# A change to a kernel

A Trainium2 kernel in Tile. Each change is traced through the code before it is run; then its result is given, and at the end why.

## The inputs

From the reference program:

~~~python
D_MODEL = 2048
BATCH = 1
SEQ = 256
DEPTH = 1
HEAD_DIM = 128
N_FOX = 6
N_SB = 6
N_MEM = 4
N_MEM_TOK = 256
D_FF = 5632
CONV_W = 3
BLOCK_Q = 128
N_BRANCH = 3
EPS = 1e-6
FOX_W = N_FOX * HEAD_DIM
SB_W = N_SB * HEAD_DIM
MEM_W = N_MEM * HEAD_DIM
IN_COLS = 3 * FOX_W + N_FOX + 3 * SB_W + MEM_W + N_BRANCH * D_MODEL
kernel_name = 'fox_stickbreak_memory_gated_hybrid'
_drawn_inputs = setup_inputs
def setup_inputs(seed: int = 0) -> dict:
    key = jax.random.key(seed)
    ks = jax.random.split(key, 24)
    f32 = jnp.float32
    nrm = lambda k, shape, fan_in: jax.random.normal(k, shape, f32) * (fan_in ** -0.5)
    gain = lambda k, shape: 1.0 + 0.05 * jax.random.normal(k, shape, f32)
    x = jax.random.normal(ks[0], (BATCH, SEQ, D_MODEL), f32)
    mem = jax.random.normal(ks[1], (BATCH, N_MEM_TOK, D_MODEL), f32)
    b_forget = (jnp.linspace(1.0, 6.0, N_FOX, dtype=f32)[None, :]
                + 0.1 * jax.random.normal(ks[4], (DEPTH, N_FOX), f32))
    return {
        'x': x,
        'mem': mem,
        'g_mix': gain(ks[2], (DEPTH, D_MODEL)),
        'w_in': nrm(ks[3], (DEPTH, D_MODEL, IN_COLS), D_MODEL),
        'b_forget': b_forget,
        'g_q_fox': gain(ks[5], (DEPTH, HEAD_DIM)),
        'g_k_fox': gain(ks[6], (DEPTH, HEAD_DIM)),
        'g_mem': gain(ks[7], (DEPTH, D_MODEL)),
        'w_mem_kv': nrm(ks[8], (DEPTH, D_MODEL, 2 * MEM_W), D_MODEL),
        'g_q_mem': gain(ks[9], (DEPTH, HEAD_DIM)),
        'g_k_mem': gain(ks[10], (DEPTH, HEAD_DIM)),
        'w_br_fox': nrm(ks[11], (DEPTH, FOX_W, D_MODEL), FOX_W),
        'w_br_sb': nrm(ks[12], (DEPTH, SB_W, D_MODEL), SB_W),
        'w_br_mem': nrm(ks[13], (DEPTH, MEM_W, D_MODEL), MEM_W),
        'b_gate': 0.01 * jax.random.normal(ks[14], (DEPTH, N_BRANCH, D_MODEL), f32),
        'w_out': nrm(ks[15], (DEPTH, D_MODEL, D_MODEL), D_MODEL),
        'g_ffn': gain(ks[16], (DEPTH, D_MODEL)),
        'w_up': nrm(ks[17], (DEPTH, D_MODEL, 2 * D_FF), D_MODEL),
        'conv_w': nrm(ks[18], (DEPTH, CONV_W, 2 * D_FF), CONV_W),
        'conv_b': 0.01 * jax.random.normal(ks[19], (DEPTH, 2 * D_FF), f32),
        'w_down': nrm(ks[20], (DEPTH, D_FF, D_MODEL), D_FF),
    }
def setup_inputs(seed=0):
    import zlib
    import numpy as np
    out = dict(_drawn_inputs(seed))
    spreads = {}
    factors = {'g_q_fox': 6.513,
     'g_k_fox': 7.273,
     'g_mem': 8.0,
     'g_q_mem': 8.0,
     'g_k_mem': 8.0,
     'b_gate': 8.0,
     'conv_b': 29.339,
     'g_ffn': 5.923}
    for name, (base, spread) in spreads.items():
        noise = np.random.default_rng([zlib.crc32(name.encode()), seed]).standard_normal(out[name].shape)
        drawn = base * np.exp(spread * noise) if base else spread * noise
        out[name] = __import__('jax').numpy.asarray(drawn.astype(out[name].dtype))
    for name, factor in factors.items():
        out[name] = (out[name] * factor).astype(out[name].dtype)
    return out
~~~

## The kernel

This version passes the check below.

~~~python
from collections import deque
from contextlib import ExitStack
import concourse.bass as bass
import concourse.tile as tile
from concourse import mybir
from concourse.masks import make_identity
from concourse._compat import with_exitstack
F32 = mybir.dt.float32
F32R = mybir.dt.float32r
AF = mybir.ActivationFunctionType
ALU = mybir.AluOpType
AX = mybir.AxisListType
P = 128
S = 256
NT = S // P
D = 2048
KT = D // P
HD = 128
N_FOX, N_SB, N_MEM = 6, 6, 4
FOX_W, SB_W, MEM_W = N_FOX * HD, N_SB * HD, N_MEM * HD
D_FF = 5632
FT = D_FF // P
EPS = 1e-6
SCALE = HD ** -0.5
NEG = -3.0e38
C_LOGIT = 3 * FOX_W
C_SB = C_LOGIT + N_FOX
C_MQ = C_SB + 3 * SB_W
C_GATE = C_MQ + MEM_W
PIECE = 1024
WBUFS = 4
SBUFS = 3
BLOCKS = 15
WINDOW = 2
@with_exitstack
def hybrid_block(
    ctx: ExitStack,
    tc: tile.TileContext,
    x: bass.AP,
    mem: bass.AP,
    g_mix: bass.AP,
    w_in: bass.AP,
    b_forget: bass.AP,
    g_q_fox: bass.AP,
    g_k_fox: bass.AP,
    g_mem: bass.AP,
    w_mem_kv: bass.AP,
    g_q_mem: bass.AP,
    g_k_mem: bass.AP,
    w_br_fox: bass.AP,
    w_br_sb: bass.AP,
    w_br_mem: bass.AP,
    b_gate: bass.AP,
    w_out: bass.AP,
    g_ffn: bass.AP,
    w_up: bass.AP,
    conv_w: bass.AP,
    conv_b: bass.AP,
    w_down: bass.AP,
    out: bass.AP,
):
    nc = tc.nc
    nc.scalar.preload_act_table_set("natural_log_exp_and_others")
    cst = ctx.enter_context(tc.tile_pool(name="cst", bufs=1))
    wp = ctx.enter_context(tc.tile_pool(name="wp", bufs=WBUFS))
    xt_pool = ctx.enter_context(tc.tile_pool(name="xt_pool", bufs=1))
    sm = ctx.enter_context(tc.tile_pool(name="sm", bufs=4))
    pp = ctx.enter_context(tc.tile_pool(name="pp", bufs=8, space=bass.MemoryType.PSUM))
    def bank(name):
        return pp.tile([P, 512], F32, tag="bank", name=name)
    waiting, active = deque(), []
    def later(gen):
        waiting.append(gen)
    def tick():
        while waiting and len(active) < WINDOW:
            active.append([waiting.popleft(), 0])
        for a in list(active):
            if a[1] > 0:
                a[1] -= 1
                continue
            try:
                a[1] = next(a[0]) or 0
            except StopIteration:
                active.remove(a)
    issued = set()
    def until(*names):
        while not issued.issuperset(names):
            yield
    def finish():
        while waiting or active:
            tick()
    def piece(src, a, n, name):
        raw = wp.tile([P, PIECE], F32, tag="raw", name=f"raw_{name}")
        hi = wp.tile([P, PIECE], F32R, tag="hi", bufs=SBUFS, name=f"hi_{name}")
        lo = wp.tile([P, PIECE], F32R, tag="lo", bufs=SBUFS, name=f"lo_{name}")
        m = a * n
        nc.sync.dma_start(raw[:, :m].rearrange("p (a n) -> p a n", a=a), src)
        nc.scalar.copy(hi[:, :m], raw[:, :m])
        nc.vector.tensor_tensor(lo[:, :m], raw[:, :m], hi[:, :m].bitcast(F32), ALU.subtract)
        return (
            hi[:, :m].rearrange("p (a n) -> p a n", a=a),
            lo[:, :m].rearrange("p (a n) -> p a n", a=a),
        )
    def product(x_of, w, nk, n0, n, name, before=None, first_step=2):
        ps = [bank(f"{name}_{t}") for t in range(NT)]
        wv = w.rearrange("(k p) n -> p k n", p=P)
        k = 0
        while k < nk:
            a = min(first_step if k < 2 else 2, nk - k)
            wh, wl = piece(wv[:, k : k + a, n0 : n0 + n], a, n, f"{name}_{k}")
            if before is not None:
                before(k)
            for j in range(a):
                first, last = k + j == 0, k + j == nk - 1
                xk = x_of(k + j)
                for t in range(NT):
                    xh = xk[:, t * P : (t + 1) * P]
                    xl = xk[:, S + t * P : S + (t + 1) * P]
                    o = ps[t][:, :n]
                    nc.tensor.matmul(o, lhsT=xh, rhs=wh[:, j, :], start=first, stop=False)
                    nc.tensor.matmul(o, lhsT=xl, rhs=wh[:, j, :], start=False, stop=False)
                    nc.tensor.matmul(o, lhsT=xh, rhs=wl[:, j, :], start=False, stop=last)
            tick()
            k += a
        return ps
    def split_to(dst, src, g=None):
        if g is None:
            nc.scalar.copy(dst[:, :S], src)
            nc.vector.tensor_tensor(dst[:, S:], src, dst[:, :S].bitcast(F32), ALU.subtract)
        else:
            nc.scalar.activation(dst[:, :S], src, AF.Copy, scale=g)
            nc.vector.scalar_tensor_tensor(
                dst[:, S:], src, g, dst[:, :S].bitcast(F32), ALU.mult, ALU.subtract
            )
    def transposed(dst, src, g, k, name):
        ps = bank(f"{name}_{k}")
        for j in range(2):
            for t in range(NT):
                nc.tensor.transpose(
                    ps[:, j * S + t * P : j * S + (t + 1) * P], src[:, t, (k + j) * P : (k + j + 1) * P], ident
                )
        for j in range(2):
            split_to(dst[:, k + j, :], ps[:, j * S : (j + 1) * S], g(k + j))
    ident = cst.tile([P, P], F32, name="ident")
    make_identity(nc, ident)
    xres = cst.tile([P, NT, D], F32, name="xres")
    xv = x[0].rearrange("(t p) d -> p t d", p=P)
    mv = mem[0].rearrange("(t p) d -> p t d", p=P)
    memres = xt_pool.tile([P, NT, D], F32, tag="xt", name="memres")
    def load_rows(q, srcs, name):
        n = sum(r for _, r in srcs)
        rows = cst.tile([n, P], F32, name=f"rows_{name}")
        at_row = 0
        for src, r in srcs:
            q.dma_start(rows[at_row : at_row + r, :], src)
            at_row += r
        return rows
    def to_columns(rows, dst, name):
        n = rows.shape[0]
        ps = bank(f"cols_{name}")
        nc.tensor.transpose(ps[:, :n], rows, ident[:n, :n])
        nc.vector.tensor_copy(dst, ps[:, :n])
    tiles_of = lambda g: g.rearrange("(k p) -> k p", p=P)
    def mem_piece(k):
        nc.sync.dma_start(memres[:, :, k * P : (k + 2) * P], mv[:, :, k * P : (k + 2) * P])
    rows_mem = load_rows(nc.scalar, [(tiles_of(g_mem[0]), KT)], "mem")
    mem_piece(0)
    rows_mix = load_rows(
        nc.scalar,
        [(tiles_of(g_mix[0]), KT), (tiles_of(g_ffn[0]), KT)] + [(g, 1) for g in (g_q_fox, g_k_fox, g_q_mem, g_k_mem)],
        "mix",
    )
    bfor = cst.tile([P, N_FOX], F32, name="bfor")
    nc.scalar.dma_start(bfor, b_forget[0].partition_broadcast(P))
    taps_rows = [load_rows(nc.scalar, [(tiles_of(r), 2 * FT)], f"taps{j}")
                 for j, r in enumerate((conv_w[0, 0], conv_w[0, 1], conv_w[0, 2], conv_b[0]))]
    ones = cst.tile([P, P], F32, name="ones")
    nc.gpsimd.memset(ones, 1.0)
    upto = cst.tile([P, P], F32, name="upto")
    nc.gpsimd.affine_select(
        upto, ones, pattern=[[1, P]], compare_op=ALU.is_ge, fill=0.0, base=0, channel_multiplier=-1
    )
    after = cst.tile([P, P], F32, name="after")
    nc.gpsimd.affine_select(
        after, ones, pattern=[[-1, P]], compare_op=ALU.is_gt, fill=0.0, base=0, channel_multiplier=1
    )
    qscale = cst.tile([P, 1], F32, name="qscale")
    nc.vector.memset(qscale, SCALE)
    gmem_c = cst.tile([P, KT], F32, name="gmem_c")
    to_columns(rows_mem, gmem_c, "mem")
    gmix_c = cst.tile([P, 2 * KT + 4], F32, name="gmix_c")
    gmem = lambda k: gmem_c[:, k : k + 1]
    gmix = lambda k: gmix_c[:, k : k + 1]
    gffn = lambda k: gmix_c[:, KT + k : KT + k + 1]
    gh = cst.tile([P, 4], F32, name="gh")
    taps = cst.tile([P, 4, 2 * FT], F32, name="taps")
    def constants():
        to_columns(rows_mix, gmix_c, "mix")
        for c, s in enumerate((SCALE, 1.0, SCALE, 1.0)):
            nc.vector.tensor_scalar_mul(gh[:, c : c + 1], gmix_c[:, 2 * KT + c : 2 * KT + c + 1], s)
        yield
        for j in range(4):
            to_columns(taps_rows[j], taps[:, j], f"taps{j}")
            yield
    def rsqrt_mean(dst, ss, n, count, name):
        a = sm.tile([P, 16], F32, tag="nwa", name=f"nwa_{name}")
        t = sm.tile([P, 16], F32, tag="nwt", name=f"nwt_{name}")
        y = sm.tile([P, 16], F32, tag="nwy", name=f"nwy_{name}")
        a, t, y = a[:, :n], t[:, :n], y[:, :n]
        nc.vector.tensor_scalar(a, ss, 1.0 / count, EPS, ALU.mult, ALU.add)
        nc.scalar.activation(t, a, AF.Ln)
        nc.scalar.activation(y, t, AF.Exp, scale=-0.5)
        nc.vector.tensor_tensor(t, y, y, ALU.mult)
        nc.vector.scalar_tensor_tensor(t, t, -0.5, a, ALU.mult, ALU.mult)
        nc.vector.scalar_tensor_tensor(dst, t, 1.5, y, ALU.add, ALU.mult)
    def square_part(ss, src, n, name):
        for t in range(NT):
            junk = sm.tile([P, 512], F32, tag="junk", bufs=2, name=f"junk_{name}_{t}_{n}")
            nc.scalar.activation(
                junk, src[:, t, n * 512 : (n + 1) * 512], AF.Square, accum_out=ss[:, t, n : n + 1]
            )
    def row_rstd(dst, ss, name):
        tot = sm.tile([P, NT], F32, tag="tot", name=f"tot_{name}")
        nc.vector.tensor_reduce(tot, ss, AX.X, ALU.add)
        rsqrt_mean(dst, tot, NT, D, name)
    rstd = cst.tile([P, NT], F32, name="rstd")
    rstd_m = cst.tile([P, NT], F32, name="rstd_m")
    rstd_f = cst.tile([P, NT], F32, name="rstd_f")
    ssm = cst.tile([P, NT, 4], F32, name="ssm")
    ssx = cst.tile([P, NT, 4], F32, name="ssx")
    ssf = cst.tile([P, NT, 4], F32, name="ssf")
    mix = ctx.enter_context(ExitStack())
    op = mix.enter_context(tc.tile_pool(name="op", bufs=1))
    bp = mix.enter_context(tc.tile_pool(name="bp", bufs=BLOCKS))
    gp = mix.enter_context(tc.tile_pool(name="gp", bufs=3))
    def block(name, dt=F32):
        return bp.tile([P, 1024], dt, tag="blk", name=name)
    def heads_of(b):
        return b.rearrange("p (h s) -> p h s", h=4)
    def rows_of(b):
        return b.rearrange("p (t n) -> p t n", t=NT)
    def plain_heads(ps, rs, name):
        y = rows_of(block(f"y_{name}"))
        for t in range(NT):
            nc.scalar.activation(y[:, t], ps[t], AF.Copy, scale=rs[:, t : t + 1])
        return y
    def norm_heads(ps, rs, name):
        y = plain_heads(ps, rs, name)
        ss = sm.tile([P, NT * 4], F32, tag="hss", name=f"hss_{name}")
        for t in range(NT):
            sq = sm.tile([P, 512], F32, tag="junk", bufs=2, name=f"sq_{name}_{t}")
            nc.scalar.activation(sq, y[:, t], AF.Square)
            nc.vector.tensor_reduce(
                ss[:, t * 4 : (t + 1) * 4], sq.rearrange("p (h d) -> p h d", h=4), AX.X, ALU.add
            )
        r = sm.tile([P, NT * 4], F32, tag="hr", name=f"hr_{name}")
        rsqrt_mean(r, ss, NT * 4, HD, name)
        for t in range(NT):
            yt = y[:, t].rearrange("p (h d) -> p h d", h=4)
            nc.vector.tensor_tensor(
                yt, yt, r[:, t * 4 : (t + 1) * 4].unsqueeze(2).to_broadcast([P, 4, HD]), ALU.mult
            )
        return y
    def heads_T(y, dst, gs, delay, name):
        yield delay
        for pr in range(2):
            ps = bank(f"hT_{name}_{pr}")
            for j in range(2):
                for t in range(NT):
                    h = 2 * pr + j
                    nc.tensor.transpose(
                        ps[:, j * S + t * P : j * S + (t + 1) * P], y[:, t, h * HD : (h + 1) * HD], ident
                    )
            out_v = dst[:, 2 * pr : 2 * pr + 2].rearrange("p h s -> p (h s)")
            if gs[pr] is None:
                nc.vector.tensor_copy(out_v, ps)
            else:
                nc.vector.tensor_scalar(out_v, ps, gs[pr], None, ALU.mult)
            if pr == 0:
                yield
        issued.add(name)
    memT = op.tile([P, KT, 2 * S], F32R, tag="ot", name="memT")
    transposed(memT, memres, gmem, 0, "mT")
    def next_mem(k):
        if k == 0:
            for kk in range(2, KT, 2):
                mem_piece(kk)
        if k % 2 == 0 and k + 2 < KT:
            transposed(memT, memres, gmem, k + 2, "mT")
    def mem_squares():
        for j in range(4):
            yield 1
            square_part(ssm, memres, j, "m")
        row_rstd(rstd_m, ssm, "m")
    later(mem_squares())
    ps = product(lambda k: memT[:, k], w_mem_kv[0], KT, 0, MEM_W, "mk", before=next_mem, first_step=1)
    for j in range(4):
        c = slice(j * 512, (j + 1) * 512)
        nc.sync.dma_start(xres[:, :, c], xv[:, :, c])
    finish()
    kmT = heads_of(block("kmT"))
    y = norm_heads(ps, rstd_m, "mk")
    xT = xt_pool.tile([P, KT, 2 * S], F32R, tag="xt", name="xT")
    def x_parts():
        for k in range(0, KT, 2):
            transposed(xT, xres, gmix, k, "xT")
            yield
        for j in range(4):
            square_part(ssx, xres, j, "x")
            yield
        row_rstd(rstd, ssx, "x")
    later(constants())
    later(heads_T(y, kmT, (gh[:, 3:4], gh[:, 3:4]), 2, "mk"))
    tick()
    later(x_parts())
    ps = product(lambda k: memT[:, k], w_mem_kv[0], KT, MEM_W, MEM_W, "mv")
    vm = rows_of(block("vm"))
    for t in range(NT):
        nc.scalar.activation(vm[:, t], ps[t], AF.Copy, scale=rstd_m[:, t : t + 1])
    proj = lambda n0, n, name: product(lambda k: xT[:, k], w_in[0], KT, n0, n, name)
    oT = op.tile([P, N_FOX + N_SB + N_MEM, 2 * S], F32R, tag="ot", name="oT")
    def softmax_rows(dst, src, name):
        nm = sm.tile([P, 1], F32, tag="nm", name=f"nm_{name}")
        nc.vector.tensor_reduce(nm, src, AX.X, ALU.max, negate=True)
        rs = sm.tile([P, 1], F32, tag="rs", name=f"rs_{name}")
        nc.scalar.activation(dst, src, AF.Exp, bias=nm, accum_out=rs)
        nc.vector.reciprocal(rs, rs)
        nc.vector.tensor_scalar(dst, dst, rs, None, ALU.mult)
    def weighted(pT, v, h, oh, o):
        c = slice((h % 4) * HD, (h % 4 + 1) * HD)
        vh = v[h // 4]
        nc.tensor.matmul(o[:, :S], lhsT=vh[:, 0, c], rhs=pT[:, :S], start=True, stop=False)
        nc.tensor.matmul(o[:, P:S], lhsT=vh[:, 1, c], rhs=pT[:, S : S + P], start=False, stop=True)
        split_to(oT[:, oh, :], o[:, :S])
    ps = proj(C_MQ, MEM_W, "mq")
    finish()
    qm = heads_of(block("qm"))
    y = norm_heads(ps, rstd, "mq")
    later(heads_T(y, qm, (gh[:, 2:3], gh[:, 2:3]), 2, "mq"))
    def mem_head(h):
        yield from until("mk", "mq")
        b = block(f"sm_{h}")
        s = b[:, : NT * S].rearrange("p (i s) -> p i s", i=NT)
        pT = b[:, NT * S :].rearrange("p (j s) -> p j s", j=NT)
        sp = bank(f"spm_{h}")
        for i in range(NT):
            nc.tensor.matmul(
                sp[:, i * S : (i + 1) * S], lhsT=qm[:, h, i * P : (i + 1) * P], rhs=kmT[:, h], start=True, stop=True
            )
        for i in range(NT):
            softmax_rows(s[:, i], sp[:, i * S : (i + 1) * S], f"m{h}_{i}")
        yield 2
        tp = bank(f"tpm_{h}")
        for i in range(NT):
            for j in range(NT):
                nc.tensor.transpose(tp[:, j * S + i * P : j * S + (i + 1) * P], s[:, i, j * P : (j + 1) * P], ident)
        nc.vector.tensor_copy(b[:, NT * S :], tp)
        yield
        for j in range(NT):
            nc.tensor.matmul(
                sp[:, :S], lhsT=vm[:, j, h * HD : (h + 1) * HD], rhs=pT[:, j], start=j == 0, stop=j == NT - 1
            )
        split_to(oT[:, N_FOX + N_SB + h, :], sp[:, :S])
    qk = [None] * 3
    vf = [None] * 2
    for c in range(3):
        ps = proj(c * 512, 512, f"f{c}")
        qk[c] = heads_of(block(f"qk_fox{c}"))
        y = norm_heads(ps, rstd, f"f{c}")
        gs = [gh[:, 0:1] if 4 * c + 2 * pr < N_FOX else gh[:, 1:2] for pr in range(2)]
        if c == 0:
            for h in range(N_MEM):
                later(mem_head(h))
        later(heads_T(y, qk[c], gs, 2, f"f{c}"))
    ps = proj(1536, 512, "f3")
    vf[0] = rows_of(block("vf0"))
    for t in range(NT):
        nc.scalar.activation(vf[0][:, t], ps[t], AF.Copy, scale=rstd[:, t : t + 1])
    ps = proj(2048, 262, "f4")
    vf[1] = rows_of(block("vf1"))
    fl = cst.tile([P, NT, N_FOX], F32, name="fl")
    for t in range(NT):
        nc.scalar.activation(vf[1][:, t, :256], ps[t][:, :256], AF.Copy, scale=rstd[:, t : t + 1])
        nc.vector.scalar_tensor_tensor(
            fl[:, t], ps[t][:, 256:262], rstd[:, t : t + 1], bfor, ALU.mult, ALU.add
        )
    lf = cst.tile([P, NT, N_FOX], F32, name="lf")
    ab = cst.tile([P, NT, N_FOX], F32, name="ab")
    cq = cst.tile([P, NT, N_FOX], F32, name="cq")
    nc.scalar.activation(ab, fl, AF.Abs)
    nc.scalar.activation(ab, ab, AF.Exp, scale=-1.0)
    nc.scalar.activation(ab, ab, AF.Ln, bias=1.0)
    nc.vector.scalar_tensor_tensor(lf, fl, 0.0, ab, ALU.min, ALU.subtract)
    def running_sums():
        yield 1
        cps = bank("cps")
        nc.tensor.matmul(cps[:, :N_FOX], lhsT=upto, rhs=lf[:, 0], start=True, stop=True)
        nc.tensor.matmul(cps[:, 8 : 8 + N_FOX], lhsT=ones, rhs=lf[:, 0], start=True, stop=False)
        nc.tensor.matmul(cps[:, 8 : 8 + N_FOX], lhsT=upto, rhs=lf[:, 1], start=False, stop=True)
        nc.vector.tensor_copy(cq[:, 0], cps[:, :N_FOX])
        nc.vector.tensor_copy(cq[:, 1], cps[:, 8 : 8 + N_FOX])
        issued.add("sums")
    def fox_head(h):
        yield from until("sums", "f0", "f1", "f2")
        q, k = qk[h // 4][:, h % 4], qk[(N_FOX + h) // 4][:, (N_FOX + h) % 4]
        b = block(f"fx_{h}")
        cb = b[:, :S].rearrange("p (j s) -> p j s", j=NT)
        ck = b[:, S : 2 * S]
        s = (b[:, 2 * S : 2 * S + P], b[:, 2 * S + P : 3 * S + P])
        pT = b[:, : 3 * P]
        nc.vector.tensor_copy(cb, cq[:, :, h : h + 1].to_broadcast([P, NT, P]))
        yield
        A = bank(f"fa_{h}")
        B = bank(f"fb_{h}")
        for j in range(NT):
            nc.tensor.matmul(A[:, j * P : (j + 1) * P], lhsT=cb[:, j], rhs=ident, start=True, stop=True)
        nc.tensor.matmul(B[:, :P], lhsT=q[:, :P], rhs=k[:, :P], start=True, stop=True)
        nc.tensor.matmul(A[:, S:], lhsT=q[:, P:], rhs=k, start=True, stop=True)
        nc.scalar.copy(ck, A[:, :S])
        for i, sp in enumerate((B[:, :P], A[:, S:])):
            nk = (i + 1) * P
            nc.vector.scalar_tensor_tensor(s[i], sp, cq[:, i, h : h + 1], ck[:, :nk], ALU.add, ALU.subtract)
            nc.gpsimd.affine_select(
                s[i][:, nk - P :], s[i][:, nk - P :], pattern=[[-1, P]], compare_op=ALU.is_ge,
                fill=NEG, base=0, channel_multiplier=1,
            )
            softmax_rows(s[i], s[i], f"f{h}_{i}")
        yield 2
        tp = B[:, P:]
        nc.tensor.transpose(tp[:, :P], s[0], ident)
        nc.tensor.transpose(tp[:, P : 2 * P], s[1][:, :P], ident)
        nc.tensor.transpose(tp[:, 2 * P :], s[1][:, P:], ident)
        nc.vector.tensor_copy(pT, tp)
        yield
        weighted(pT, vf, h, h, A)
    later(running_sums())
    for h in range(N_FOX):
        later(fox_head(h))
    qs = [None] * 3
    vs = [None] * 2
    for c in range(3):
        ps = proj(C_SB + c * 512, 512, f"s{c}")
        qs[c] = heads_of(block(f"qk_sb{c}"))
        y = plain_heads(ps, rstd, f"s{c}")
        gs = [qscale if 4 * c + 2 * pr < N_SB else None for pr in range(2)]
        later(heads_T(y, qs[c], gs, 0, f"s{c}"))
    ps = proj(C_SB + 1536, 512, "s3")
    vs[0] = rows_of(block("vs0"))
    for t in range(NT):
        nc.scalar.activation(vs[0][:, t], ps[t], AF.Copy, scale=rstd[:, t : t + 1])
    ps = proj(C_SB + 2048, 256, "s4")
    vs[1] = rows_of(block("vs1"))
    for t in range(NT):
        nc.scalar.activation(vs[1][:, t, :256], ps[t][:, :256], AF.Copy, scale=rstd[:, t : t + 1])
    W3 = 3 * P
    def diagonal(a):
        for c in (0, S):
            nc.gpsimd.affine_select(
                a[:, c : c + P], a[:, c : c + P], pattern=[[1, P]], compare_op=ALU.is_gt,
                fill=0.0, base=0, channel_multiplier=-1,
            )
    def sb_head(h):
        yield from until("s0", "s1", "s2")
        q, k = qs[h // 4][:, h % 4], qs[(N_SB + h) // 4][:, (N_SB + h) % 4]
        b = block(f"sb_{h}")
        lb, l1 = b[:, :W3], b[:, W3 : 2 * W3]
        Z = bank(f"z_{h}")
        z = Z[:, :W3]
        nc.tensor.matmul(z[:, :S], lhsT=k[:, :P], rhs=q, start=True, stop=True)
        nc.tensor.matmul(z[:, S:], lhsT=k[:, P:], rhs=q[:, P:], start=True, stop=True)
        nc.scalar.activation(lb, z, AF.Abs)
        nc.scalar.activation(lb, lb, AF.Exp, scale=-1.0)
        nc.scalar.activation(lb, lb, AF.Ln, bias=1.0)
        nc.vector.scalar_tensor_tensor(lb, z, 0.0, lb, ALU.min, ALU.subtract)
        nc.vector.tensor_tensor(l1, lb, z, ALU.subtract)
        diagonal(l1)
        yield 2
        r = bank(f"r_{h}")
        nc.tensor.matmul(r[:, :S], lhsT=after, rhs=l1[:, :S], start=True, stop=False)
        nc.tensor.matmul(r[:, P:S], lhsT=ones, rhs=l1[:, S:], start=False, stop=True)
        nc.tensor.matmul(r[:, S:W3], lhsT=after, rhs=l1[:, S:], start=True, stop=True)
        nc.vector.tensor_tensor(lb, lb, r[:, :W3], ALU.add)
        nc.scalar.activation(lb, lb, AF.Exp)
        diagonal(lb)
        yield 1
        weighted(lb, vs, h, N_FOX + h, Z)
    for h in range(N_SB):
        later(sb_head(h))
    mT = [None] * (KT // 2)
    branches = ((w_br_fox, 0, N_FOX, 0), (w_br_mem, N_FOX + N_SB, N_MEM, 2), (w_br_sb, N_FOX, N_SB, 1))
    def merged_T(acc, n):
        yield 1
        for pr in range(2):
            m = block(f"mT_{n}_{pr}", F32R).rearrange("p (j s) -> p j s", j=2)
            tp = bank(f"mt_{n}_{pr}")
            for j in range(2):
                for t in range(NT):
                    c = (2 * pr + j) * P
                    nc.tensor.transpose(tp[:, j * S + t * P : j * S + (t + 1) * P], acc[:, t, c : c + P], ident)
            for j in range(2):
                split_to(m[:, j], tp[:, j * S : (j + 1) * S])
            mT[2 * n + pr] = m
            yield
    for n in range(4):
        n0 = n * 512
        gate = []
        for b in range(3):
            bg = gp.tile([P, 512], F32, tag="bg", name=f"bg_{n}_{b}")
            nc.sync.dma_start(bg, b_gate[0, b, n0 : n0 + 512].partition_broadcast(P))
            ps = proj(C_GATE + b * D + n0, 512, f"g{n}_{b}")
            g = rows_of(block(f"g_{n}_{b}"))
            for t in range(NT):
                nc.vector.scalar_tensor_tensor(g[:, t], ps[t], rstd[:, t : t + 1], bg, ALU.mult, ALU.add)
            if n > 0:
                nc.scalar.activation(g, g, AF.Sigmoid)
            gate.append(g)
        if n == 0:
            finish()
            for g in gate:
                nc.scalar.activation(g, g, AF.Sigmoid)
        acc = rows_of(block(f"acc_{n}"))
        for i, (w, k0, nk, b) in enumerate(branches):
            ps = product(lambda k: oT[:, k0 + k], w[0], nk, n0, 512, f"b{n}_{b}")
            for t in range(NT):
                g = gate[b]
                if i == 0:
                    nc.vector.tensor_tensor(acc[:, t], g[:, t], ps[t], ALU.mult)
                else:
                    nc.vector.tensor_tensor(g[:, t], g[:, t], ps[t], ALU.mult)
                    nc.vector.tensor_tensor(acc[:, t], acc[:, t], g[:, t], ALU.add)
        later(merged_T(acc, n))
    hT = xt_pool.tile([P, KT, 2 * S], F32R, tag="xt", name="hT")
    rb = cst.tile([P, NT, P], F32, name="rb")
    rbc = cst.tile([P, S], F32, name="rbc")
    def hidden_T(n):
        yield
        transposed(hT, xres, gffn, 4 * n, "hT")
        transposed(hT, xres, gffn, 4 * n + 2, "hT")
        square_part(ssf, xres, n, "f")
        yield
        if n == 3:
            row_rstd(rstd_f, ssf, "f")
            nc.vector.tensor_copy(rb, rstd_f.unsqueeze(2).to_broadcast([P, NT, P]))
            yield 2
            rp = bank("rp")
            for t in range(NT):
                nc.tensor.matmul(rp[:, t * P : (t + 1) * P], lhsT=rb[:, t], rhs=ident, start=True, stop=True)
            nc.vector.tensor_copy(rbc, rp[:, :S])
    for n in range(4):
        c = slice(n * 512, (n + 1) * 512)
        ps = product(lambda k: mT[k // 2][:, k % 2], w_out[0], KT, n * 512, 512, f"o{n}")
        for t in range(NT):
            nc.vector.tensor_tensor(xres[:, t, c], xres[:, t, c], ps[t], ALU.add)
        later(hidden_T(n))
    mix.close()
    ff = ctx.enter_context(tc.tile_pool(name="ff", bufs=2))
    aT = ff.tile([P, FT, 2 * S], F32R, bufs=1, name="aT")
    upv = w_up[0].rearrange("(k p) n -> p k n", p=P)
    pads = []
    def padded():
        for i in range(2):
            u = ff.tile([P, S + 2], F32, bufs=1, name=f"u_{i}")
            nc.vector.memset(u[:, 0:2], 0.0)
            pads.append(u)
    ys = {}
    def conv(ps, f, s):
        if not pads:
            padded()
        ct = s * FT + f
        cr = ff.tile([P, S], F32, tag="cr", bufs=2, name=f"cr_{f}_{s}")
        nc.scalar.copy(cr, ps[:, S:])
        u = pads[f % 2]
        nc.vector.tensor_tensor(cr, cr, ps[:, :S], ALU.add)
        nc.vector.tensor_tensor(u[:, 2:], cr, rbc, ALU.mult)
        y = ff.tile([P, S], F32, tag="y", bufs=6, name=f"y_{f}_{s}")
        tap = lambda j: taps[:, j, ct : ct + 1]
        nc.scalar.activation(y, u[:, 2:], AF.Identity, scale=tap(2), bias=tap(3))
        nc.vector.scalar_tensor_tensor(y, u[:, 1 : S + 1], tap(1), y, ALU.mult, ALU.add)
        nc.vector.scalar_tensor_tensor(y, u[:, 0:S], tap(0), y, ALU.mult, ALU.add)
        if s == 0:
            nc.scalar.activation(y, y, AF.Silu)
            ys[f] = y
        else:
            g = ys.pop(f)
            nc.vector.tensor_tensor(g, g, y, ALU.mult)
            split_to(aT[:, f, :], g)
        return
        yield
    for f0 in range(0, FT, 4):
        for s in range(2):
            ps = [bank(f"u{f0 + i}_{s}") for i in range(4)]
            c0 = s * D_FF + f0 * P
            for k in range(0, KT, 2):
                hi, lo = piece(upv[:, k : k + 2, c0 : c0 + 512], 2, 512, f"u{f0}_{s}_{k}")
                for j in range(2):
                    first, last = k + j == 0, k + j == KT - 1
                    for i in range(4):
                        c = slice(i * P, (i + 1) * P)
                        nc.tensor.matmul(ps[i], lhsT=hi[:, j, c], rhs=hT[:, k + j, :], start=first, stop=False)
                        nc.tensor.matmul(
                            ps[i][:, :S], lhsT=lo[:, j, c], rhs=hT[:, k + j, :S], start=False, stop=last
                        )
                tick()
            for i in range(4):
                later(conv(ps[i], f0 + i, s))
    ov = out[0].rearrange("(t p) d -> p t d", p=P)
    for n in range(4):
        c = slice(n * 512, (n + 1) * 512)
        ps = product(lambda k: aT[:, k], w_down[0], FT, n * 512, 512, f"d{n}")
        for t in range(NT):
            o = sm.tile([P, 512], F32, tag="junk", bufs=2, name=f"o_{n}_{t}")
            nc.vector.tensor_tensor(o, xres[:, t, c], ps[t], ALU.add)
            nc.scalar.dma_start(ov[:, t, c], o)
_INS = [
    'x', 'mem', 'g_mix', 'w_in', 'b_forget', 'g_q_fox', 'g_k_fox', 'g_mem', 'w_mem_kv', 'g_q_mem', 'g_k_mem',
    'w_br_fox', 'w_br_sb', 'w_br_mem', 'b_gate', 'w_out', 'g_ffn', 'w_up', 'conv_w', 'conv_b', 'w_down',
]
_OUTS = [((1, 256, 2048), 'float32')]
def kernel(**inputs):
    import numpy as _np
    import concourse.bacc as _bacc
    import concourse.tile as _tile
    from concourse import mybir as _mybir
    from concourse.bass_utils import run_bass_kernel_spmd as _run
    nc = _bacc.Bacc("TRN2", target_bir_lowering=False, num_devices=1)
    arrays, args = {}, []
    for name in _INS:
        a = _np.ascontiguousarray(inputs[name])
        arrays[f"in_{name}_dram"] = a
        args.append(nc.dram_tensor(f"in_{name}_dram", a.shape, _mybir.dt.from_np(a.dtype), kind="ExternalInput").ap())
    for i, (shape, dtype) in enumerate(_OUTS):
        dt = _mybir.dt.from_np(_np.dtype(dtype))
        args.append(nc.dram_tensor(f"out_{i}_dram", shape, dt, kind="ExternalOutput").ap())
    with _tile.TileContext(nc) as tc:
        hybrid_block(tc, *args)
    r = _run(nc, [arrays], core_ids=[0])
    got = tuple(r.results[0][f"out_{i}_dram"] for i in range(len(_OUTS)))
    return got[0]
~~~

## The check

Each version is built for the chip and then run in the instruction-level simulator with its race detector on. The run must end, and the outputs must be finite and agree with the reference within bounds. A version can fail by a data race, a semaphore race, a deadlock, NaN or inf, wrong values, a read of memory that it has not written, or a refusal by the build. The simulator fills memory that was never written with NaN and refuses most reads of bytes that still belong to an earlier tile. Tile gives a tile its slot at its first write; tiles of one tag take their slots in the order in which the code first writes them, while other ready work may be reordered; a deadlock over slots is found when the kernel is built. The race detector takes semaphore waits and drains, with what follows from them, as order. Queue order serves between TensorE's matmuls and transposes, except in the row-tile case below; on another engine it does not order a compute instruction's write after an earlier compute instruction's read, whatever the distance. It also counts as data races, when nothing orders them, two engines on one PSUM bank and 32-partition quadrant, reads included; two matmuls from different row tiles of one tiling mode into one bank and quadrant; and two Pool instructions in which different Q7 cores both read or both write the same 16 partitions, the cores being counted from each operand's start partition. A wait on an engine's compute instruction covers its earlier compute instructions. Most reads of SBUF or PSUM bytes last written under another tensor's name are refused, padding included.

## Change 1, to the kernel above

~~~diff
--- before.py
+++ after.py
@@ -29,8 +29,9 @@
 C_GATE = C_MQ + MEM_W
 PIECE = 1024
 WBUFS = 4
-SBUFS = 3
-BLOCKS = 15
+SBUFS = 4
+PINNED = 10
+BLOCKS = 14
 WINDOW = 2
 @with_exitstack
 def hybrid_block(
@@ -89,14 +90,18 @@
     def finish():
         while waiting or active:
             tick()
+    pinned = [True]
+    def pin(ins):
+        if pinned[0]:
+            tc.keep_in_program_order(ins)
     def piece(src, a, n, name):
         raw = wp.tile([P, PIECE], F32, tag="raw", name=f"raw_{name}")
         hi = wp.tile([P, PIECE], F32R, tag="hi", bufs=SBUFS, name=f"hi_{name}")
         lo = wp.tile([P, PIECE], F32R, tag="lo", bufs=SBUFS, name=f"lo_{name}")
         m = a * n
         nc.sync.dma_start(raw[:, :m].rearrange("p (a n) -> p a n", a=a), src)
-        nc.scalar.copy(hi[:, :m], raw[:, :m])
-        nc.vector.tensor_tensor(lo[:, :m], raw[:, :m], hi[:, :m].bitcast(F32), ALU.subtract)
+        pin(nc.scalar.copy(hi[:, :m], raw[:, :m]))
+        pin(nc.vector.tensor_tensor(lo[:, :m], raw[:, :m], hi[:, :m].bitcast(F32), ALU.subtract))
         return (
             hi[:, :m].rearrange("p (a n) -> p a n", a=a),
             lo[:, :m].rearrange("p (a n) -> p a n", a=a),
@@ -110,16 +115,18 @@
             wh, wl = piece(wv[:, k : k + a, n0 : n0 + n], a, n, f"{name}_{k}")
             if before is not None:
                 before(k)
-            for j in range(a):
+            order = [(j, t) for j in range(a) for t in range(NT)]
+            if k + a == nk:
+                order.sort(key=lambda jt: jt[1])
+            for j, t in order:
                 first, last = k + j == 0, k + j == nk - 1
                 xk = x_of(k + j)
-                for t in range(NT):
-                    xh = xk[:, t * P : (t + 1) * P]
-                    xl = xk[:, S + t * P : S + (t + 1) * P]
-                    o = ps[t][:, :n]
-                    nc.tensor.matmul(o, lhsT=xh, rhs=wh[:, j, :], start=first, stop=False)
-                    nc.tensor.matmul(o, lhsT=xl, rhs=wh[:, j, :], start=False, stop=False)
-                    nc.tensor.matmul(o, lhsT=xh, rhs=wl[:, j, :], start=False, stop=last)
+                xh = xk[:, t * P : (t + 1) * P]
+                xl = xk[:, S + t * P : S + (t + 1) * P]
+                o = ps[t][:, :n]
+                nc.tensor.matmul(o, lhsT=xh, rhs=wh[:, j, :], start=first, stop=False)
+                nc.tensor.matmul(o, lhsT=xl, rhs=wh[:, j, :], start=False, stop=False)
+                nc.tensor.matmul(o, lhsT=xh, rhs=wl[:, j, :], start=False, stop=last)
             tick()
             k += a
         return ps
@@ -128,9 +135,11 @@
             nc.scalar.copy(dst[:, :S], src)
             nc.vector.tensor_tensor(dst[:, S:], src, dst[:, :S].bitcast(F32), ALU.subtract)
         else:
-            nc.scalar.activation(dst[:, :S], src, AF.Copy, scale=g)
-            nc.vector.scalar_tensor_tensor(
-                dst[:, S:], src, g, dst[:, :S].bitcast(F32), ALU.mult, ALU.subtract
+            pin(nc.scalar.activation(dst[:, :S], src, AF.Copy, scale=g))
+            pin(
+                nc.vector.scalar_tensor_tensor(
+                    dst[:, S:], src, g, dst[:, :S].bitcast(F32), ALU.mult, ALU.subtract
+                )
             )
     def transposed(dst, src, g, k, name):
         ps = bank(f"{name}_{k}")
@@ -159,21 +168,13 @@
         n = rows.shape[0]
         ps = bank(f"cols_{name}")
         nc.tensor.transpose(ps[:, :n], rows, ident[:n, :n])
-        nc.vector.tensor_copy(dst, ps[:, :n])
+        pin(nc.vector.tensor_copy(dst, ps[:, :n]))
     tiles_of = lambda g: g.rearrange("(k p) -> k p", p=P)
     def mem_piece(k):
         nc.sync.dma_start(memres[:, :, k * P : (k + 2) * P], mv[:, :, k * P : (k + 2) * P])
     rows_mem = load_rows(nc.scalar, [(tiles_of(g_mem[0]), KT)], "mem")
     mem_piece(0)
-    rows_mix = load_rows(
-        nc.scalar,
-        [(tiles_of(g_mix[0]), KT), (tiles_of(g_ffn[0]), KT)] + [(g, 1) for g in (g_q_fox, g_k_fox, g_q_mem, g_k_mem)],
-        "mix",
-    )
     bfor = cst.tile([P, N_FOX], F32, name="bfor")
-    nc.scalar.dma_start(bfor, b_forget[0].partition_broadcast(P))
-    taps_rows = [load_rows(nc.scalar, [(tiles_of(r), 2 * FT)], f"taps{j}")
-                 for j, r in enumerate((conv_w[0, 0], conv_w[0, 1], conv_w[0, 2], conv_b[0]))]
     ones = cst.tile([P, P], F32, name="ones")
     nc.gpsimd.memset(ones, 1.0)
     upto = cst.tile([P, P], F32, name="upto")
@@ -195,12 +196,23 @@
     gh = cst.tile([P, 4], F32, name="gh")
     taps = cst.tile([P, 4, 2 * FT], F32, name="taps")
     def constants():
+        rows_mix = load_rows(
+            nc.sync,
+            [(tiles_of(g_mix[0]), KT), (tiles_of(g_ffn[0]), KT)]
+            + [(g, 1) for g in (g_q_fox, g_k_fox, g_q_mem, g_k_mem)],
+            "mix",
+        )
+        nc.sync.dma_start(bfor, b_forget[0].partition_broadcast(P))
+        taps_rows = block("taps_rows")[: 2 * FT, : 4 * P].rearrange("c (j p) -> c j p", p=P)
+        nc.sync.dma_start(taps_rows[:, :3], conv_w[0].rearrange("j (c p) -> c j p", p=P))
+        nc.sync.dma_start(taps_rows[:, 3], tiles_of(conv_b[0]))
+        yield 2
         to_columns(rows_mix, gmix_c, "mix")
         for c, s in enumerate((SCALE, 1.0, SCALE, 1.0)):
             nc.vector.tensor_scalar_mul(gh[:, c : c + 1], gmix_c[:, 2 * KT + c : 2 * KT + c + 1], s)
         yield
         for j in range(4):
-            to_columns(taps_rows[j], taps[:, j], f"taps{j}")
+            to_columns(taps_rows[:, j], taps[:, j], f"taps{j}")
             yield
     def rsqrt_mean(dst, ss, n, count, name):
         a = sm.tile([P, 16], F32, tag="nwa", name=f"nwa_{name}")
@@ -216,8 +228,10 @@
     def square_part(ss, src, n, name):
         for t in range(NT):
             junk = sm.tile([P, 512], F32, tag="junk", bufs=2, name=f"junk_{name}_{t}_{n}")
-            nc.scalar.activation(
-                junk, src[:, t, n * 512 : (n + 1) * 512], AF.Square, accum_out=ss[:, t, n : n + 1]
+            tc.keep_in_program_order(
+                nc.scalar.activation(
+                    junk, src[:, t, n * 512 : (n + 1) * 512], AF.Square, accum_out=ss[:, t, n : n + 1]
+                )
             )
     def row_rstd(dst, ss, name):
         tot = sm.tile([P, NT], F32, tag="tot", name=f"tot_{name}")
@@ -280,43 +294,69 @@
                 yield
         issued.add(name)
     memT = op.tile([P, KT, 2 * S], F32R, tag="ot", name="memT")
-    transposed(memT, memres, gmem, 0, "mT")
-    def next_mem(k):
-        if k == 0:
-            for kk in range(2, KT, 2):
-                mem_piece(kk)
-        if k % 2 == 0 and k + 2 < KT:
-            transposed(memT, memres, gmem, k + 2, "mT")
-    def mem_squares():
-        for j in range(4):
-            yield 1
-            square_part(ssm, memres, j, "m")
-        row_rstd(rstd_m, ssm, "m")
-    later(mem_squares())
-    ps = product(lambda k: memT[:, k], w_mem_kv[0], KT, 0, MEM_W, "mk", before=next_mem, first_step=1)
-    for j in range(4):
-        c = slice(j * 512, (j + 1) * 512)
-        nc.sync.dma_start(xres[:, :, c], xv[:, :, c])
-    finish()
-    kmT = heads_of(block("kmT"))
-    y = norm_heads(ps, rstd_m, "mk")
-    xT = xt_pool.tile([P, KT, 2 * S], F32R, tag="xt", name="xT")
-    def x_parts():
-        for k in range(0, KT, 2):
-            transposed(xT, xres, gmix, k, "xT")
-            yield
+    xT = None
+    def x_piece(k):
+        nc.sync.dma_start(xres[:, :, k * P : (k + 2) * P], xv[:, :, k * P : (k + 2) * P])
+    def x_squares():
         for j in range(4):
             square_part(ssx, xres, j, "x")
             yield
         row_rstd(rstd, ssx, "x")
-    later(constants())
-    later(heads_T(y, kmT, (gh[:, 3:4], gh[:, 3:4]), 2, "mk"))
-    tick()
-    later(x_parts())
-    ps = product(lambda k: memT[:, k], w_mem_kv[0], KT, MEM_W, MEM_W, "mv")
+    kv = [[bank(f"kv_{c}_{t}") for t in range(NT)] for c in range(2)]
+    kvw = w_mem_kv[0].rearrange("(k p) n -> p k n", p=P)
+    def kv_part(k, c, wh, wl):
+        for t in range(NT):
+            xh, xl = memT[:, k, t * P : (t + 1) * P], memT[:, k, S + t * P : S + (t + 1) * P]
+            o = kv[c][t]
+            nc.tensor.matmul(o, lhsT=xh, rhs=wh, start=k == 0, stop=False)
+            nc.tensor.matmul(o, lhsT=xl, rhs=wh, start=False, stop=False)
+            nc.tensor.matmul(o, lhsT=xh, rhs=wl, start=False, stop=k == KT - 1)
+    for k in range(KT):
+        if k == 0:
+            halves = []
+            for c in range(2):
+                halves.append(piece(kvw[:, :1, c * 512 : (c + 1) * 512], 1, 512, f"kv0_{c}"))
+                if c == 0:
+                    transposed(memT, memres, gmem, 0, "mT")
+                    mem_piece(2)
+        else:
+            wh, wl = piece(kvw[:, k : k + 1, :], 1, 1024, f"kv{k}")
+            halves = [(wh[:, :, c * 512 : (c + 1) * 512], wl[:, :, c * 512 : (c + 1) * 512]) for c in range(2)]
+        pinned[0] = k < PINNED
+        if k == 0:
+            kv_part(k, 0, halves[0][0][:, 0], halves[0][1][:, 0])
+        if k == 1:
+            for kk in (4, 6):
+                mem_piece(kk)
+        if 2 <= k < 6:
+            mem_piece(2 * k + 4)
+        if k == 3:
+            later(constants())
+        if 5 <= k < 9:
+            square_part(ssm, memres, k - 5, "m")
+        if k >= 6:
+            if k < 14:
+                x_piece(2 * (k - 6))
+        if k < 7:
+            transposed(memT, memres, gmem, 2 * k + 2, "mT")
+        if k == 9:
+            row_rstd(rstd_m, ssm, "m")
+            xT = xt_pool.tile([P, KT, 2 * S], F32R, tag="xt", name="xT")
+        if k >= 9:
+            transposed(xT, xres, gmix, 2 * (k - 9), "xT")
+        for c in range(1 if k == 0 else 0, 2):
+            kv_part(k, c, halves[c][0][:, 0], halves[c][1][:, 0])
+        tick()
+    transposed(xT, xres, gmix, 14, "xT")
+    while waiting or active:
+        tick()
+    kmT = heads_of(block("kmT"))
+    y = norm_heads(kv[0], rstd_m, "mk")
     vm = rows_of(block("vm"))
     for t in range(NT):
-        nc.scalar.activation(vm[:, t], ps[t], AF.Copy, scale=rstd_m[:, t : t + 1])
+        nc.scalar.activation(vm[:, t], kv[1][t], AF.Copy, scale=rstd_m[:, t : t + 1])
+    later(x_squares())
+    later(heads_T(y, kmT, (gh[:, 3:4], gh[:, 3:4]), 2, "mk"))
     proj = lambda n0, n, name: product(lambda k: xT[:, k], w_in[0], KT, n0, n, name)
     oT = op.tile([P, N_FOX + N_SB + N_MEM, 2 * S], F32R, tag="ot", name="oT")
     def softmax_rows(dst, src, name):
@@ -413,7 +453,7 @@
         A = bank(f"fa_{h}")
         B = bank(f"fb_{h}")
         for j in range(NT):
-            nc.tensor.matmul(A[:, j * P : (j + 1) * P], lhsT=cb[:, j], rhs=ident, start=True, stop=True)
+            nc.tensor.transpose(A[:, j * P : (j + 1) * P], cb[:, j], ident)
         nc.tensor.matmul(B[:, :P], lhsT=q[:, :P], rhs=k[:, :P], start=True, stop=True)
         nc.tensor.matmul(A[:, S:], lhsT=q[:, P:], rhs=k, start=True, stop=True)
         nc.scalar.copy(ck, A[:, :S])
@@ -544,7 +584,7 @@
             yield 2
             rp = bank("rp")
             for t in range(NT):
-                nc.tensor.matmul(rp[:, t * P : (t + 1) * P], lhsT=rb[:, t], rhs=ident, start=True, stop=True)
+                nc.tensor.transpose(rp[:, t * P : (t + 1) * P], rb[:, t], ident)
             nc.vector.tensor_copy(rbc, rp[:, :S])
     for n in range(4):
         c = slice(n * 512, (n + 1) * 512)
@@ -609,8 +649,12 @@
         ps = product(lambda k: aT[:, k], w_down[0], FT, n * 512, 512, f"d{n}")
         for t in range(NT):
             o = sm.tile([P, 512], F32, tag="junk", bufs=2, name=f"o_{n}_{t}")
-            nc.vector.tensor_tensor(o, xres[:, t, c], ps[t], ALU.add)
-            nc.scalar.dma_start(ov[:, t, c], o)
+            parts = 2 if n == 3 and t == NT - 1 else 1
+            for i in range(parts):
+                w = 512 // parts
+                oc, xc = slice(i * w, (i + 1) * w), slice(n * 512 + i * w, n * 512 + (i + 1) * w)
+                nc.vector.tensor_tensor(o[:, oc], xres[:, t, xc], ps[t][:, oc], ALU.add)
+                nc.scalar.dma_start(ov[:, t, xc], o[:, oc])
 _INS = [
     'x', 'mem', 'g_mix', 'w_in', 'b_forget', 'g_q_fox', 'g_k_fox', 'g_mem', 'w_mem_kv', 'g_q_mem', 'g_k_mem',
     'w_br_fox', 'w_br_sb', 'w_br_mem', 'b_gate', 'w_out', 'g_ffn', 'w_up', 'conv_w', 'conv_b', 'w_down',
~~~

### Trace

1. The hunks, in order.
- Constants: `SBUFS` 3 to 4, `PINNED = 10` new, `BLOCKS` 15 to 14; this resizes tags `hi`, `lo`, `blk`.
- `pin` wraps instructions in `piece`, `split_to` and `to_columns`; `square_part` always calls `tc.keep_in_program_order`.
- `product`: the last chunk is ordered by `t`.
- The row loads move into `constants()`, on the sync queue. The tap rows move from four `cst` tiles to one `blk` tile.
- The mk and mv products become one k loop over four `kv` banks, with `x_piece`, `x_squares` and xT transposes inside.
- `fox_head` and `hidden_T`: matmul against `ident` becomes a transpose.
- The last output tile is written in two halves.

2. Space in the mix phase, bytes per partition with 32-byte padding. `cst`: xres 16384; ident, ones, upto, after 2048; rows_mem and rows_mix 1024; taps 1408; rb and rbc 2048; gmix_c 160; gmem_c 64; fl, lf, ab, cq 256; bfor, qscale, gh 96; the rstd and ss tiles 192. That is 23680. `wp` is 12 × 4096 = 49152, `xt` 32768, `sm` 768 + 4096 + 640 = 5504, `op` 32768, `bp` 14 × 4096 = 57344, `gp` 6144. The sum is 207360. The Trainium skill's SBUF page gives about 208 KiB usable, 212992, so this fits.

3. Space in the feed-forward phase. 23680 + 49152 + 32768 + 5504 = 111104. aT is 44 × 512 × 4 = 90112, two `u` tiles 2112, `cr` 2048, `y` 6144. The sum is 211520, about 1,300 below the roughly 212,800 usable. It fits by that count; small builder constants are not printed, so a little risk remains here.

4. Can 14 blocks deadlock? Ticks are walked by hand, eight per 16-tile product.
- After the k loop: y_mk, vm. During mq, heads_T writes kmT and frees y_mk. In f0, qm comes. In f1, `mem_head` 0 and 1 hold two blocks from tick 1 to 5, then 2 and 3 from tick 6. After f1: kmT, vm, qm, y_f0, sm_2, sm_3, y_f1, which is 7.
- Across s0 to s2 (24 ticks) the fox heads run as pairs at ticks 3, 9 and 15. After tick 16 the live ones are three qk, two vf, y_s0, y_s1, fx_4, fx_5: 9.
- In gate n = 0: three qs, two vs, two sb blocks, three gates: 10.
- At n = 3: six mT, acc_2, acc_3 and three gates at most; the w_out phase has eight mT plus acc_3.
The largest count is about 11, so 14 suffice. The taps_rows block is read out by tick k = 10, before kmT exists.

5. Banks in the new loop: are eight enough? `kv` tiles take slots at first write: kv_0_* at `kv_part(0, 0)`, kv_1_* at the end of k = 0. Each `transposed` bank is read by `split_to` at once, and `to_columns` likewise. In program order the peak is 4 + 1 + 1. The kv banks end with `norm_heads(kv[0], ...)` and `vm`, before the mq banks are written.

6. Does pinning close a cycle with slots? Program order itself must then be feasible. At k = 0 two pieces are live, later one, against four slots of raw, hi and lo. Every reader is traced before its slot is needed a fourth time. junk is never read. No cycle arises; the body of `keep_in_program_order` is not printed.

7. Mem data against use. mem_piece(0) precedes the loop, 2 at k = 0, 4 and 6 at k = 1, then `mem_piece(2 * k + 4)` gives 8, 10, 12, 14 at k = 2..5. `transposed(..., 2 * k + 2)` at k = 0 reads 2, at k = 3 reads 8 (loaded at k = 2), at k = 6 reads 14 (loaded at k = 5). `kv_part` at k = 1 reads memT column 1, from transposed 0; at k = 15, column 15, from transposed 14. square_part j = 0..3 at k = 5..8 needs columns up to 16j/4 + 3, loaded by k = 5. `row_rstd` at k = 9 has all four.

8. X data. x_piece at k = 6..13 loads 0 to 14. The transposes at k = 9..15 take 0 to 12, each loaded three iterations before, and 14 follows the loop. xT reuses the slot of memres, whose last reads are at k = 6 and k = 8, before the first write at k = 9.

9. Is gmix_c written before `transposed(xT, ...)` at k = 9? `later(constants())` at k = 3; that tick issues the loads and yields 2; k = 4 and 5 count down; the k = 6 tick runs `to_columns(rows_mix, gmix_c, "mix")` and gh. Taps follow at k = 7 to 10. The write comes first, and bfor is loaded long before f4.

10. The taps_rows shapes: `[:88, :512]` viewed as 88 × 4 × 128. `conv_w[0]` rearranged gives 88 × 3 × 128 into `[:, :3]`, conv_b 88 × 128 into `[:, 3]`. All 512 columns of 88 rows are written before the transposes with `ident[:88, :88]`. Partition is dim 0, as the SBUF page demands.

11. The kv arithmetic. Each `kv[c][t]` owns a bank with `start=k == 0` and `stop=k == KT - 1`; k = 0, c = 0 is done once and skipped by `range(1 if k == 0 else 0, 2)`. The three partial products match `product`. c = 0 is K, c = 1 is V. The PSUM rule that one start clears a whole bank's bits harms nothing, since no bank is shared.

12. The last-chunk order in `product`: (0,0), (1,0), (0,1), (1,1). For each t, j = 0 still precedes j = 1, and start and stop follow k + j. All nk (4, 6, 16, 44) are even, so the final chunk has a = 2 and is never the first. Sums are unchanged.

13. Transposes: `cb.T @ ident` is what the matmul gave, and both sides are fp32. In bank A both land in columns 0..255 before `A[:, S:]` starts; ck reads A, and `weighted` restarts `o[:, :S]` only after that. Nothing accumulates across. `rp` is the same.

14. x_squares replaces x_parts: ticks 1 to 4 of mq fill ssx, tick 5 gives rstd, `finish()` follows, then `norm_heads(ps, rstd, "mq")`. heads_T for mk reaches `issued.add` at tick 5, so `mem_head` proceeds.

15. Output halves: `w = 256`, oc 0:256 and 256:512, xc 1536 + the same. Each DMA reads only its own half of `o`, and together they cover the tile.

16. Weighing: no fault found. The riskiest new access is xT taking the slot of memres while gmix_c comes from a deferred generator; the tick at k = 6 and the last square_part at k = 8 close it. The margin of about 1,300 bytes in the feed-forward phase is the remaining doubt. The forecast is a pass.

Verdict before the run: it passes the check (chance of passing: 85 in 100).

### Result

The version passed the check.

## Why change 1 passed

A near version read memory that it had not written, or went out of bounds:

~~~text
RuntimeError: Attempt to read data for sbuf tensor gmix_c_94 (id: 16) accessed memory that's uninitialized
~~~

From that version to this one:

~~~diff
--- before.py
+++ after.py
@@ -31,5 +31,5 @@
 WBUFS = 4
 SBUFS = 4
-PINNED = 16
+PINNED = 10
 BLOCKS = 14
 WINDOW = 2
@@ -197,5 +197,4 @@
     taps = cst.tile([P, 4, 2 * FT], F32, name="taps")
     def constants():
-        yield 4
         rows_mix = load_rows(
             nc.sync,
~~~

The easiest place to break is `gmix_c`. It is written only inside the deferred generator `constants()`, by `to_columns(rows_mix, gmix_c, "mix")`, yet the main loop reads it directly in `transposed(xT, xres, gmix, 2 * (k - 9), "xT")` from k = 9.

In this version `later(constants())` is called at k = 3. That iteration's `tick()` issues the loads and reaches `yield 2`. The ticks at k = 4 and 5 count down, and k = 6 writes `gmix_c`, three iterations before the first read.

The near version begins the generator with `yield 4`. The tick at k = 3 only starts the delay, k = 4 to 7 count down, and k = 8 issues the loads. Then k = 9 and 10 count down and the write comes at k = 11, after the reads at k = 9, 10 and 11 (the `transposed` call precedes `tick()`). Its message names `gmix_c_94` as uninitialized. The other differing line, `PINNED`, changes which instructions are pinned but not the order in which this write and these reads are traced.

The rule, from the message and the code's order: a tile's first write must be traced before its first read. Tile derives dependencies from traced accesses, so a read placed first has no writer to wait for. The pass shows the simulator accepts this order. A chip run is not run.

The trace in hindsight. The forecast was right. Step 9 decided it, counting the ticks from k = 3 to the write at k = 6; step 8 gives the first reader at k = 9.

Step 1 puts `x_squares` inside the k loop. It is only defined before the loop, and `later(x_squares())` queues it after the loop, as step 14 has it.

Step 4 says the fox heads "run as pairs at ticks 3, 9 and 15". Recounted, the second head of each pair starts one tick later, at 4, 10 and 16; the nine live blocks after tick 16 stand. Its ten blocks in gate n = 0 are one too many: the last sb heads end at tick 18 and the third gate is written after tick 24, so nine are live together. Step 5's peak of 4 + 1 + 1 banks is also one too many in program order, since each `transposed` bank is read before the next bank of `to_columns` is written. Both errors are on the safe side.

Step 6's "junk is never read" holds for the tile in `square_part`, not for the tag: `sq` is read by `tensor_reduce` and `o` by a DMA.

The byte sums, 207360 and 211520, recount correctly. Step 6 rests on the unprinted `keep_in_program_order`. The result settles its slot doubt and the margin of about 1,300 bytes.

To carry over. When a constant's load moves into a deferred generator, count the ticks through every `yield` to its first write, and check that this precedes the first direct read in the main loop.
